# A change to a kernel

A Trainium2 kernel in Tile. Each change is traced through the code before it is run; then its result is given, and at the end why.

## The inputs

From the reference program:

~~~python
D_MODEL = 1024
BATCH = 1
SEQ = 1024
DEPTH = 1
HEAD_DIM = 64
ATTN_HEADS = 8
ATTN_WIDTH = ATTN_HEADS * HEAD_DIM
ROPE_DIM = HEAD_DIM // 4
ROPE_THETA = 500000.0
DILATED_PATTERNS = ((128, 1), (512, 4), (2048, 16))
HG_HEADS = 4
HG_EXPAND = 128
HG_VDIM = 128
HG_KDIM = HG_HEADS * HG_EXPAND
HG_WIDTH = HG_HEADS * HG_VDIM
HG_CHUNK = 64
MIX_WIDTH = ATTN_WIDTH + HG_WIDTH
IN_SIZES = (ATTN_WIDTH, ATTN_WIDTH, ATTN_WIDTH, HG_KDIM, HG_KDIM, HG_WIDTH, HG_WIDTH)
IN_COLS = sum(IN_SIZES)
D_FF = 2816
EPS = 1e-6
NEG_INF = -1e30
kernel_name = 'hymba_longnet_hgrn2_macaron_block'
_drawn_inputs = setup_inputs
def setup_inputs(seed: int = 0) -> dict:
    key = jax.random.key(seed)
    ks = jax.random.split(key, 20)
    f32 = jnp.float32
    def nrm(k, shape, fan_in):
        return jax.random.normal(k, shape, f32) * (fan_in ** -0.5)
    def gain(k, shape):
        return 1.0 + 0.02 * jax.random.normal(k, shape, f32)
    return {
        'x': jax.random.normal(ks[0], (BATCH, SEQ, D_MODEL), f32),
        'ffn1_norm': gain(ks[1], (DEPTH, D_MODEL)),
        'ffn1_w1': nrm(ks[2], (DEPTH, D_MODEL, D_FF), D_MODEL),
        'ffn1_w3': nrm(ks[3], (DEPTH, D_MODEL, D_FF), D_MODEL),
        'ffn1_w2': nrm(ks[4], (DEPTH, D_FF, D_MODEL), D_FF),
        'mix_norm': gain(ks[5], (DEPTH, D_MODEL)),
        'w_in': nrm(ks[6], (DEPTH, D_MODEL, IN_COLS), D_MODEL),
        'q_norm': gain(ks[7], (DEPTH, HEAD_DIM)),
        'k_norm': gain(ks[8], (DEPTH, HEAD_DIM)),
        'hg_lb_logits': 0.1 * jax.random.normal(ks[9], (DEPTH + 1, HG_KDIM), f32),
        'hg_out_norm': gain(ks[10], (DEPTH, HG_VDIM)),
        'w_out': nrm(ks[11], (DEPTH, MIX_WIDTH, D_MODEL), MIX_WIDTH),
        'ffn2_norm': gain(ks[12], (DEPTH, D_MODEL)),
        'ffn2_w1': nrm(ks[13], (DEPTH, D_MODEL, D_FF), D_MODEL),
        'ffn2_w3': nrm(ks[14], (DEPTH, D_MODEL, D_FF), D_MODEL),
        'ffn2_w2': nrm(ks[15], (DEPTH, D_FF, D_MODEL), D_FF),
    }
def setup_inputs(seed=0):
    import zlib
    import numpy as np
    out = dict(_drawn_inputs(seed))
    spreads = {}
    factors = {'ffn1_norm': 5.018,
     'mix_norm': 3.17,
     'q_norm': 8.0,
     'k_norm': 8.0,
     'hg_out_norm': 6.46,
     'ffn2_norm': 7.812}
    for name, (base, spread) in spreads.items():
        noise = np.random.default_rng([zlib.crc32(name.encode()), seed]).standard_normal(out[name].shape)
        drawn = base * np.exp(spread * noise) if base else spread * noise
        out[name] = __import__('jax').numpy.asarray(drawn.astype(out[name].dtype))
    for name, factor in factors.items():
        out[name] = (out[name] * factor).astype(out[name].dtype)
    return out
~~~

## The kernel

This version passes the check below. Parts that the changes do not touch are left out, as marked.

~~~python
from contextlib import ExitStack
from functools import partial
from itertools import chain
import numpy as np
import concourse.bass as bass
import concourse.tile as tile
from concourse import mybir
from concourse.masks import make_identity
from concourse._compat import with_exitstack
F32 = mybir.dt.float32
F32R = mybir.dt.float32r
I32 = mybir.dt.int32
# ... lines 13 to 16 left out
PSUM = bass.MemoryType.PSUM
DRAM = bass.MemoryType.DRAM
P = 128
S = 1024
D = 1024
FF = 2816
NT = S // P
KT = D // P
FT = FF // P
HD = 64
NPAIR = 4
HG = 4
# ... lines 29 to 32 left out
MIDDLE = """X2 X1 X0 f00 X3 f01 f10 M34 q20 me0 po0 f11 f20 q21 f21 q22 M35 M36 M37 me2 xn0 p0 me1 po1 xn1 q0 X4 M30 po2 xn2
a0 b0 M31 c0 d0 p1 q1 M32 c1 d1 M33 a1 f30 M44 f31 b1 p2 q2 q23 me3 M45 c2 d2 po3 xn3 X5 a2 M46 M47 b2
p3 a3 b3 M40 M41 M42 M43 q3 M54 M55 c3 f40 M56 f41 q24 d3 me4 po4 xn4 M57 p4 e4 q4 i4 M50 g4 f4 X6 h4 l4
m4 n4 k4 M51 M52 u4 o4 M53 f50 w4 x4 y4 f51 M64 j4 q25 X7 M65 M66 z4 M67 v4 M60 me5 po5 xn5 p5 e5 q5 f5
i5 j5 g5 h5 M61 n5 M62 k5 u5 o5 v5 l5 m5 M63 M77 f60 w5 f61 x5 q26 me6 po6 xn6 y5 M71 M75 M70 M76 p6 q6
g6 e6 f6 z5 i6 h6 M72 M74 M73 l6 m6 k6 n6 o6 w6 u6 f71 swap H00 x6 f70 q27 G01 y6 G10 v6 me7 po7 j6 A01
xn7 z6 p7 q7 G00 a00 A00 D01 e7 i7 P01 D00 P00 f7 C01 n7 S00 k7 d00 G11 o7 A10 C00 D10 g7 h7 w7 a01 l7 d01
j7 x7 P10 u7 v7 Q00 m7 Q01 a10 d10 a11 C10 A11 D11 y7 P11 z7 C11 d11 O00 O01 Q10 O10 Q11 O11"""
# ... lines 41 to 43 left out
BTAG = ("b00", "b01", "b10", "b11")
ORDEREDO = {mybir.EngineType.PE}
TEng = lambda nc: nc.vector
TAKE = (((0, 1), (1, 1), (2, 1)), ((0, 0), (1, 0), (2, 0), (3, 1)), ((3, 0), (4, 1), (5, 1), (4, 0), (6, 1)),
        ((7, 1), (5, 0), (6, 0), (7, 0)))
TPOOL = [(t, 1) for t in range(3, 8)]
HORDER = (0, 1, 2, 3, 4, 5, 6, 7, 8, 9, 10, 12, 13, 14, 11, 15)
HSEQ = "ppppppppppppppppppppppppppppppppppppppppppppppppprpprprpppprppprpppprpppprprppppprprppppprprpprprppppprppppppppppppprrpppprppppprprpppppprpppprrpprrppprprprrppprprppprprpprprppprpppppppppppppprpppppppprppprprpppppprprpprprpprrpprrprrrppprpprrprprppprpprpppprppppppppppprprpppprprpprppprppprprpprprrprrprpppprprprprprrprrprrrrpppppprpprprpprprprrppp"
ORDEREDH = {mybir.EngineType.PE}
# ... lines 53 to 66 stand in the diff
b3 q4 g4 S00 xn5 a00 c3 A00 me6 d00 p5 A10 D00 q5 i4 b1 i5 j4 q27 P00 e5 me7 D10 f5 G11 h4 e4 l4 P01 po7
d3 C00 m4 n5 xn7 a01 f4 g5 o5 Q00 C01 d01 A11 po6 k4 n4 xn6 w4 u4 p7 o4 O00 x4 p6 a10 v4 q7 e6 q6 i7
# ... lines 69 to 77 stand in the diff
ORDERED = {mybir.EngineType.PE}
CH = 64
NCH = S // CH
EPS = 1e-6
BIG = 1e30
PATTERNS = ((128, 1), (512, 4), (2048, 16))
@with_exitstack
def hymba_kernel(ctx: ExitStack, tc: tile.TileContext, a, out, stop=None):
    nc = tc.nc
    mm = nc.tensor.matmul
# ... lines 88 to 94 left out
    dram = ctx.enter_context(tc.tile_pool(name="dram", bufs=1, space=DRAM))
    xs = [[dram.tile([P, D], F32, name=f"xs{i}_{t}") for t in range(NT)] for i in range(2)]
    gd = [[[dram.tile([P, 4, n, 2 * P], F32, name=f"gd{i}_{c}_{j}") for j in range(7)] for c, n in enumerate(CHUNKS)]
          for i in range(2)]
    def pool(name, bufs=1, st=ctx, **kw):
        return st.enter_context(tc.tile_pool(name=name, bufs=bufs, reuse_waits="tile", **kw))
    def split(rhi, rlo, src, eng=None):
        nc.scalar.copy(rhi, src)
        (eng or nc.vector).tensor_sub(rlo, src, rhi.bitcast(F32))
# ... lines 104 to 107 left out
    def rms(t, x_t, junk, wk, eps=EPS):
        ss = wk.tile([P, 1], F32, tag="ss", name=f"ss{t}", bufs=2)
        nc.scalar.activation(junk, x_t, AF.Square, accum_out=ss)
        ms = wk.tile([P, 1], F32, tag="ms", name=f"ms{t}", bufs=2)
        nc.vector.tensor_scalar(ms, ss, 1.0 / D, eps, op0=ALU.mult, op1=ALU.add)
# ... lines 113 to 115 left out
    def normed(t, x_t, gain_bc, wk, bufs=2, eps=EPS):
        rstd = rms(t, x_t, wk.tile([P, D], BF16, tag="junk", name=f"junk{t}"), wk, eps)
        xn = wk.tile([P, D], F32, tag="x", name=f"xn{t}", bufs=bufs)
        nc.vector.scalar_tensor_tensor(xn, x_t, rstd, gain_bc, op0=ALU.mult, op1=ALU.mult)
# ... lines 120 to 128 left out
    def token_pieces(t, xn, cb, tmp, ps, tag, bufs):
# ... lines 130 to 134 left out
        def turn(g):
            def go():
                pt = ps.tile([P, 4, P], F32, tag=tag, name=f"pt{t}_{g}", bufs=bufs)
                for k in range(4):
                    nc.tensor.transpose(pt[:, k, :], xn()[g][:, k * P:(k + 1) * P], ident)
                v[g] = flat(pt)
# ... lines 141 to 151 left out
        else:
            t1, t2, t3, t4 = (("t", i) for i in range(4))
            r |= {"e": lambda: nc.vector.tensor_sub(temp(0), v[0], val(0, 0)),
# ... lines 155 to 161 left out
                  "u": high(4, t2), "v": low(4, t2),
                  "w": lambda: nc.gpsimd.tensor_sub(temp(3), val(1, 0), v[t2]),
                  "x": lambda: nc.gpsimd.tensor_add(v[t4], v[t4], val(1, 1)),
                  "y": high(6, t4), "z": low(6, t4)}
        return {k + str(t): f for k, f in r.items()}
    def load_gain(name, wk):
        g = wk.tile([P, D], F32, tag="gain", name=f"gain_{name}")
        nc.scalar.dma_start(g, a[name])
        return g
    def operands(pl, order):
        return {c: pl.tile([P, 4, 2, 512], F32R, name=f"cb{c}") for c in order}
    def token_side(t, xn, cb, tmp, ps, tag, bufs):
        s = t % 4
        def unit(c, j):
            return cb[c][:, s, j, :]
        def val(c, j):
            return unit(c, j).bitcast(F32)
        p1, p2 = [flat(p) for p in transposed(t, xn, ps, tag, bufs)]
        if t < 4:
            split(unit(0, 0), unit(0, 1), p1)
            split(unit(1, 0), unit(1, 1), p2)
            return
        t1, t2, t3 = (tmp(i) for i in range(3))
# ... lines 185 to 187 left out
        nc.scalar.copy(x12, p1)
        nc.vector.tensor_sub(t3, p2, x12)
        split(unit(2, 0), unit(2, 1), p2)
        nc.vector.tensor_sub(t2, p2, t1)
        split(unit(5, 0), unit(5, 1), t3, nc.gpsimd)
        split(unit(3, 0), unit(3, 1), t1, TEng(nc))
        split(unit(4, 0), unit(4, 1), t2)
        t4 = tmp(3)
        nc.gpsimd.tensor_sub(t4, val(1, 0), t2)
        nc.gpsimd.tensor_add(t4, t4, val(1, 1))
        split(unit(6, 0), unit(6, 1), t4)
    def hidden(i, cb, wa, wb, wc, go, sg, ps, nraw=4):
        w13 = a[f"ffn{i + 1}_w13"]
        raws, first, gates, whole, loads, ahead = {}, {}, {}, {}, [], {}
        waiting = []
        def load(fp, wi, c):
            r = wa.tile([P, KT, P], F32, tag="raw", name=f"raw{fp}_{wi}_{c}", bufs=nraw)
            loads.append(nc.sync.dma_start(r, w13[2 * fp + c, wi]))
            raws[fp, wi, c] = flat(r[:, 0:4, :]), flat(r[:, 4:8, :])
        def parts(src, eng=None):
            w = wa.tile([P, 2, 512], F32R, tag="w", name="wparts", bufs=4)
            split(w[:, 0, :], w[:, 1, :], src, eng)
            return w
        def product(bank, w, c, start):
            for k in range(4):
                ks = slice(k * P, k * P + P)
                for wj, bj in ((0, 0), (0, 1), (1, 0)):
                    mm(bank, w[:, wj, ks], cb[c][:, :, bj, ks], start=(start and k == 0 and (wj, bj) == (0, 0)),
                       stop=(k == 3 and wj == 1), skip_group_check=True)
        def half(n):
            return wb.tile([P, 512], F32, tag="c", name=n, bufs=NC)
        def gate(fp, r):
            if (fp, r) not in gates:
                gates[fp, r] = sg[0].tile([P, 3, 512], F32, tag=BTAG[(2 * fp + r) % 4], name=f"g{fp}_{r}")
            return gates[fp, r]
        def out(fp, wi, r, c, ap, early=False):
            if early:
                if wi == 0:
                    ahead[fp] = go.tile([P, 512], F32, tag="go", name=f"u{fp}", bufs=NGO)
# ... lines 227 to 229 left out
            if wi == 0:
                nc.scalar.activation(g, ap, AF.Silu)
            else:
                (nc.vector if (r, c) in ((0, 0), (1, 1)) else nc.gpsimd).tensor_mul(g, g, ap)
        def tail(fp):
            ch, k = PLACE[fp]
            if fp in ahead:
                nc.scalar.copy(gate(fp, 0)[:, 0, :], ahead.pop(fp))
            g = [gate(fp, r) for r in range(2)]
            v = [flat(g[r][:, 0:2, :]).rearrange("p (q e t) -> p e q t", e=2, t=P) for r in range(2)]
            a11, a21, a12, a22 = v[0][:, 0], v[0][:, 1], v[1][:, 0], v[1][:, 1]
            s1, s2 = (g[r][:, 2, :].rearrange("p (q t) -> p q t", t=P) for r in range(2))
            last = fp == FT // 2 - 1
            def emit(c, src, q0, q1):
# ... lines 244 to 250 stand in the diff
                    nc.sync.dma_start(gd[i][ch][c][:, q0:q1, k, :], w.bitcast(F32).rearrange("p q a t -> p q (a t)"))
                return put
            def sums():
                nc.gpsimd.tensor_add(s1, a21, a22)
                nc.gpsimd.tensor_sub(a21, a11, a21)
                nc.gpsimd.tensor_sub(s2, s1, a11)
            def fourth():
                nc.gpsimd.tensor_sub(s1, a12, s2)
            def both(c, src):
                return [emit(c, src, 0, 2), emit(c, src, 2, 4)] if last else [emit(c, src, 0, 4)]
            sums()
            r = []
            for c, src in ((3, s1), (0, a11), (4, s2), (5, a21)):
                r += both(c, src)
            f = both(1, a12)
            f[0] = (lambda go_on: lambda: (fourth(), go_on()))(f[0])
            r += f
            for c, src in ((6, a22), (2, s1)):
                r += both(c, src)
            return r
        def some(n=1):
            for _ in range(n):
                if waiting:
                    waiting.pop(0)()
        def begin(fp, wi):
            load(fp, wi, 0)
            whole[fp, wi] = parts(raws[fp, wi, 0][0], nc.gpsimd if (i, fp, wi) in EPOOL else None)
        def early(fp, wi):
            if (fp, wi) not in whole:
                begin(fp, wi)
            a12 = raws[fp, wi, 0][1]
            bank = ps.tile([P, 4, P], F32, tag="y", name=f"ba{fp}_{wi}", bufs=6)
            product(bank, whole.pop((fp, wi)), 0, True)
            c1 = half(f"c1{fp}_{wi}")
            nc.scalar.copy(c1, flat(bank))
            first[fp, wi] = bank, c1
            some()
            return a12, bank
        def early2(fp, wi, a12, bank):
            product(bank, parts(a12), 1, False)
            out(fp, wi, 0, 0, flat(bank))
            some()
        prepared = {}
        def prepare(fp, wi, loaded=False):
            if not loaded:
                load(fp, wi, 1)
            (a11, a12), (a21, a22) = raws[fp, wi, 0], raws.pop((fp, wi, 1))
            s1, s2, s3, s4 = (wc.tile([P, 512], F32, tag="s", name=f"s{j}", bufs=4) for j in range(4))
            nc.gpsimd.tensor_add(s1, a21, a22)
            nc.gpsimd.tensor_sub(s2, s1, a11)
            nc.gpsimd.tensor_sub(s3, a11, a21)
            nc.gpsimd.tensor_sub(s4, a12, s2)
            prepared[fp, wi] = a22, s1, s2, s3, s4
        def late(fp, wi, a12=None, defer=None):
            if (fp, wi) not in prepared:
                prepare(fp, wi)
            bank, c1 = first.pop((fp, wi))
            a22, s1, s2, s3, s4 = prepared.pop((fp, wi))
            bb = ps.tile([P, 4, P], F32, tag="y", name=f"bb{fp}_{wi}", bufs=6)
# ... lines 310 to 327 left out
            def two():
# ... lines 329 to 333 left out
            if defer is None:
                two()
                if wi == 1:
                    some(len(waiting))
                    waiting.extend(tail(fp))
# ... lines 339 to 341 left out
        def pieces(fp, wi):
            v, key = {}, f"{fp}{wi}"
            def high(n, c):
                def go():
                    v[n] = wa.tile([P, 2, 512], F32R, tag="w", name="wparts", bufs=4)
                    nc.scalar.copy(v[n][:, 0, :], raws[fp, wi, 0][c])
                return go
            def low(n, c):
                def go():
                    eng = nc.gpsimd if (i, n + key) in LPOOL else nc.vector
                    eng.tensor_sub(v[n][:, 1, :], raws[fp, wi, 0][c], v[n][:, 0, :].bitcast(F32))
                return go
            def p1():
                v["b"] = ps.tile([P, 4, P], F32, tag="y", name=f"ba{fp}_{wi}", bufs=6)
                product(v["b"], v["w"], 0, True)
            def copy():
                c1 = half(f"c1{fp}_{wi}")
                nc.scalar.copy(c1, flat(v["b"]))
                first[fp, wi] = v["b"], c1
            def p2():
                product(v["b"], v["v"], 1, False)
# ... lines 363 to 365 left out
            return {"G" + key: lambda: load(fp, wi, 0), "H" + key: lambda: load(fp, wi, 1),
                    "A" + key: high("w", 0), "D" + key: low("w", 0), "P" + key: p1, "C" + key: copy,
# ... lines 368 to 370 left out
        def rest():
            for fp in range(FT // 2):
                for wi in range(2):
                    defer = [] if (fp, wi) == (FT // 2 - 1, 1) else None
                    if (fp, wi) in begun:
                        late(fp, wi)
                    else:
                        late(fp, wi, early(fp, wi), defer)
            return defer
# ... lines 380 to 389 stand in the diff
                    b[e, d] = sg.tile([P, 3, 512], F32, tag=f"b{e}{d}", name=f"b{e}{d}_{ch}")
                b[e, d] = b[e, d][:, 0:n, :]
                nc.sync.dma_start(b[e, d], a[f"ffn{i + 1}_w2"][f0 + e:f0 + 2 * n:2, :, d * 512:d * 512 + 512]
# ... lines 393 to 399 stand in the diff
        def work(n):
# ... lines 401 to 524 stand in the diff
    cb = operands(pool("cb1", st=big), ORDER[:5])
    sx = ExitStack()
    xp = pool("xin", st=sx)
    x_in = [xp.tile([P, D], F32, name=f"x{t}") for t in range(4)]
    wa = pool("f1a", st=st, side="right")
    wc = pool("f1c", st=st, side="right")
    wb = pool("f1b", st=st, side="right")
    go_ = pool("f1g", st=st, side="right")
    sgs = []
    ps = pool("ps1", st=st, space=PSUM)
    pieces, rest = hidden(0, cb, wa, wb, wc, go_, sgs, ps, NRAW[0])
    with ExitStack() as s2:
        wk = pool("n1", st=s2, side="right")
        g1 = wk.tile([P, D], F32, tag="gain", name="g1")
        stat, todo = {}, {}
        def fetch(t):
            if t >= 4:
                x_in.append(wk.tile([P, D], F32, tag="xi", name=f"x{t}", bufs=4))
            nc.sync.dma_start(x_in[t], a["x"][t])
            if t == 0:
                nc.sync.dma_start(g1, a["ffn1_norm"])
# ... lines 546 to 548 left out
        def mean(t):
            ms = wk.tile([P, 1], F32, tag="ms", name=f"ms{t}", bufs=8)
            nc.vector.tensor_scalar(ms, stat[t], 1.0 / D, EPS, op0=ALU.mult, op1=ALU.add)
# ... lines 552 to 556 left out
        def scale(t):
            nc.vector.scalar_tensor_tensor(x_in[t], x_in[t], stat[t], g1, op0=ALU.mult, op1=ALU.mult)
        def swap():
            sx.close()
            cb.update(operands(pool("cb1b", st=big), ORDER[5:]))
        for t in range(NT):
            todo |= {k + str(t): partial(f, t) for k, f in (("X", fetch), ("q2", square), ("me", mean), ("po", power), ("xn", scale))}
            todo |= token_pieces(t, lambda t=t: halves(x_in[t]), cb,
                                 lambda i: wk.tile([P, 512], F32, tag=f"tmp{i}", name=f"t{i}", bufs=TB[i]), ps,
                                 *(("tr", 2), ("y", 6))[t % 2])
        todo["swap"] = swap
        for fp in range(2):
            for wi in range(2):
                todo |= pieces(fp, wi)
        with tc.manual_schedule(engines=ORDERED1):
            for n in START.split():
                todo.pop(n)()
    sg = pool("y1s", st=st, side="right")
# ... lines 575 to 581 stand in the diff
    so = pool("y1o", st=big)
    for c in ORDER:
        so.tile([P, 3, 2, 512], F32R, tag=f"o{c}", name=f"o{c}_")
    ac = pool("y1c", st=st, side="right")
    wk = pool("n1b", st=st, side="right")
# ... lines 587 to 598 stand in the diff
        def one():
            rstd.append(rms(t, acc, wb.tile([P, D], BF16, tag="c", name=f"junk{t}", bufs=NC), wk, 4 * EPS))
            nc.scalar.dma_start(xs[0][t], acc)
        def two():
            for hf in range(2):
                cs = slice(hf * 512, hf * 512 + 512)
# ... lines 605 to 611 stand in the diff
    for hf in range(2):
        hH.append(hp_.tile([P, KT, 512], F32R, name=f"hH{hf}"))
        hL.append(hp_.tile([P, KT, 512], F32R, name=f"hL{hf}"))
    def across(t):
        for g, pt in enumerate(transposed(t, halves(normal[t]), ps, "y", 6)):
            ks, tsl = slice(4 * g, 4 * g + 4), slice(t % 4 * P, (t % 4 + 1) * P)
            split(hH[t // 4][:, ks, tsl], hL[t // 4][:, ks, tsl], pt)
    sig = pool("sig", st=big).tile([P, 512], F32, name="sig")
    hw = []
    def begin():
        raw = wa.tile([P, KT, P], F32, tag="raw", name="hraw", bufs=NRAW[0])
        nc.sync.dma_start(raw, a["w_hg"][0])
        for c in range(2):
            hw.append(wa.tile([P, 2, 512], F32R, tag="w", name=f"hw_{c}", bufs=4))
            split(hw[c][:, 0, :], hw[c][:, 1, :], flat(raw[:, 4 * c:4 * c + 4, :]), nc.gpsimd)
    def ahead():
        u = ps.tile([P, 512], F32, tag="tr", name="pj_", bufs=2)
        for k in range(KT):
            ks = slice(k % 4 * P, (k % 4 + 1) * P)
            for wj, r in ((0, hH), (0, hL), (1, hH)):
                mm(u, hw[k // 4][:, wj, ks], r[0][:, k, :],
                   start=(k == 0 and (wj, r) == (0, hH)), stop=(k == KT - 1 and wj == 1))
        nc.scalar.activation(sig, u, AF.Sigmoid)
    with tc.manual_schedule(engines=ORDEREDT):
        for what in TAIL:
            if what == "b":
                begin()
            elif what == "p":
                ahead()
            elif what < 0:
                rest(-what)
# ... lines 643 to 680 left out
    ww = mc.enter_context(tc.tile_pool(name="ww", bufs=1, side="right", reuse_waits="tile"))
    with ExitStack() as st:
        hp = st.enter_context(tc.tile_pool(name="hg", bufs=2, side="right", reuse_waits="tile"))
        ps = st.enter_context(tc.tile_pool(name="psh", bufs=2, space=PSUM, reuse_waits="tile"))
# ... lines 685 to 691 left out
        def weights(j):
            w = []
            for c in range(2):
                raw = ww.tile([P, 4, P], F32, tag="raw", name=f"hraw{j}_{c}", bufs=3)
                last = nc.sync.dma_start(raw, a["w_hg"][j, :, 4 * c:4 * c + 4, :])
                w.append(ww.tile([P, 2, 4, P], F32R, tag="w", name=f"hw{j}_{c}", bufs=4))
                split(w[c][:, 0], w[c][:, 1], raw, nc.gpsimd if j in HPOOL else None)
            return w, last
        w0, last = weights(0)
        with tc.issue_after(last.ins):
            constants()
        def wide(n, bufs=2):
            return hp.tile([P, S], F32, tag=n, name=n, bufs=bufs)
        head = [{} for _ in range(HG)]
        def project(j):
            w = w0 if j == 0 else weights(j)[0]
            u = []
            for hf in range(2):
# ... lines 710 to 712 left out
                u.append(ps.tile([P, 512], F32, tag="pj", name=f"pj{j}_{hf}", bufs=3))
# ... lines 714 to 749 left out
        def query(h, u):
            qd = head[h]["qd"] = wide("qd")
            for c in range(2):
                cs = slice(c * 512, c * 512 + 512)
# ... lines 754 to 764 left out
        def recur(h):
# ... lines 766 to 784 left out
            def finish(half):
                r = R[half]
                sq = hp.tile([P, 512], F32, tag="sq", name=f"sq{h}_{half}", bufs=1)
                nc.scalar.activation(sq, r, AF.Square)
                yield
                pss = ps.tile([P, 512], F32, tag="m", name=f"pss{h}_{half}", bufs=3)
                mm(pss, ones, sq, start=True, stop=True)
                rs = hp.tile([P, 512], F32, tag="rs", name=f"rs{h}_{half}", bufs=3)
                nc.scalar.activation(rs, pss, AF.Sqrt, scale=1.0 / P, bias=eps_t)
                nc.vector.reciprocal(rs, rs)
                nc.vector.tensor_mul(rs, r.rearrange("p a b -> p (a b)"), rs)
                m = mixR[:, h, half * 512:half * 512 + 512]
                def gated():
                    nc.vector.scalar_tensor_tensor(m, rs, won, m, op0=ALU.mult, op1=ALU.mult)
                if "gate" in d:
                    gated()
                else:
                    d.setdefault("then", []).append(gated)
# ... lines 803 to 835 left out
        todo = {"p": chain(*(project(j) for j in HORDER)), "r": chain(*(recur(h) for h in range(HG)))}
# ... lines 837 to 844 left out
    with ExitStack() as st:
        ap = st.enter_context(tc.tile_pool(name="at", bufs=2, side="right", reuse_waits="tile"))
        ps = st.enter_context(tc.tile_pool(name="psa", bufs=2, space=PSUM, reuse_waits="tile"))
# ... lines 848 to 850 left out
                raw = ww.tile([P, 2, 384], F32, tag="raw", name=f"araw{pr}_{k}", bufs=3)
# ... lines 852 to 957 left out
        def go(g, n=1):
            for _ in range(n):
                if g is not None:
                    next(g, None)
        steps = [(pr, t) for pr in range(NPAIR) for t in range(NT)]
        weights(0)
        gc = None
        with tc.manual_schedule(engines=ORDERED):
            for i in range(len(steps) + 4):
                old = gc
                ga = stage_a(*steps[i]) if i < len(steps) else None
                gs = stage_s(*steps[i - 2]) if 2 <= i < len(steps) + 2 else None
# ... lines 970 to 972 left out
                if i == len(steps):
                    big.close()
                    cb = operands(pool("cb2", st=big), (2, 3, 4, 5))
# ... lines 976 to 987 left out
    sg = pool("y2s", st=s4, side="right")
    wk = pool("n2", st=s4, side="right")
    with ExitStack() as st:
        op = pool("po", st=st, side="right")
        ps = pool("pso", st=s5, space=PSUM)
        order = (4, 5, 6, 7, 0, 1, 2, 3)
        wo, py, xo, xn = {}, {}, {}, {}
# ... lines 995 to 998 left out
        def banks(t):
            for hf in range(2):
                py[t, hf] = ps.tile([P, 512], F32, tag="y", name=f"po{t}_{hf}", bufs=6)
        def products(t, m, order=order):
            for l, j in ((0, 0), (0, 1), (1, 0)):
                for hf in range(2):
                    mm(py[t, hf], mixed(t, m, l), wo[m][:, hf, j, :],
                       start=(m == order[0] and (l, j) == (0, 0)), stop=(m == order[-1] and l == 1))
        stat, part = {}, {}
        def fetch(t):
            xo[t] = sg.tile([P, 3, 512], F32, tag=BTAG[t % 4], name=f"xo2{t}")
            nc.sync.dma_start(flat(xo[t][:, 0:2, :]), xs[0][t])
        def total(t, hf):
            nc.vector.scalar_tensor_tensor(xo[t][:, hf, :], py[t, hf], 2.0, xo[t][:, hf, :], op0=ALU.mult, op1=ALU.add)
        def square(t):
# ... lines 1014 to 1016 left out
            nc.scalar.dma_start(xs[1][t], c)
        def mean(t):
            ms = wk.tile([P, 1], F32, tag="ms", name=f"ms{t}", bufs=8)
            nc.vector.tensor_scalar(ms, stat[t], 1.0 / D, 4 * EPS, op0=ALU.mult, op1=ALU.add)
# ... lines 1021 to 1025 left out
        def scale(t):
            if t < NT - 1:
                c = flat(xo[t][:, 0:2, :])
                xn[t] = halves(c)
                nc.vector.scalar_tensor_tensor(c, c, stat[t], g3, op0=ALU.mult, op1=ALU.mult)
                return
            xn[t] = [pools[0].tile([P, 512], F32, tag="c", name=f"xn{t}_{hf}", bufs=NC) for hf in range(2)]
            for hf in range(2):
                nc.vector.scalar_tensor_tensor(xn[t][hf], xo[t][:, hf, :], stat[t], halves(g3)[hf],
                                               op0=ALU.mult, op1=ALU.mult)
        def unit(t, m):
            o = order if t < NT - 1 else LASTM
            if m == o[0]:
                banks(t)
            products(t, m, o)
        pools = []
        def swap():
            st.close()
            wb, wa, wc, go = pools[:] = [pool(n, st=s4, side="right") for n in ("f2b", "f2a", "f2c", "f2g")]
            for _ in range(4):
                wa.tile([P, 2, 512], F32R, tag="w", name="w_", bufs=4)
            pieces, rest = hidden(1, cb, wa, wb, wc, go, [sg], ps)
            pools.append(rest)
            for fp in range(2):
                for wi in range(2):
                    part.update(pieces(fp, wi))
        part["swap"] = swap
        for t in range(NT):
            part |= {k + str(t): partial(f, t) for k, f in (("X", fetch), ("q2", square), ("me", mean), ("po", power), ("xn", scale))}
            part |= {f"f{t}{hf}": partial(total, t, hf) for hf in range(2)}
            part |= {f"M{t}{m}": partial(unit, t, m) for m in range(KT)}
            part |= token_pieces(t, lambda t=t: xn[t], cb, lambda i, t=t: (*xn[t], xo[t][:, 2, :], xn[t][0])[i], ps,
                                 *(("y", 6) if t in OTHER else ("tr", 2)))
        with tc.manual_schedule(engines=ORDEREDO):
            for t in range(3):
                banks(t)
            for n, m in enumerate(order):
                wo[m] = op.tile([P, 2, 2, 512], F32R, tag=f"w{m}", name=f"wo{m}")
                for hf in range(2):
                    if (2 * n + hf) % 3 == 0:
                        raws = sg.tile([P, 3, 512], F32, tag=("t2", "b01")[(2 * n + hf) // 3 % 2], name=f"oraw{m}_{hf}")
                    raw = raws[:, (2 * n + hf) % 3, :]
                    last = nc.sync.dma_start(raw, a["w_out"][m][:, hf * 512:hf * 512 + 512])
                    split(wo[m][:, hf, 0, :], wo[m][:, hf, 1, :], raw)
                for t in range(3):
                    products(t, m)
            cb.update(operands(pool("cb2c", st=big), (6,)))
            with tc.issue_after(last.ins):
                g3 = flat(sg.tile([P, 3, 512], F32, tag="t2", name="g3")[:, 0:2, :])
                nc.sync.dma_start(g3, a["ffn2_norm"])
        with tc.manual_schedule(engines=ORDERED1):
            for n in MIDDLE.split():
                part.pop(n)()
    wb, wa, wc, go_, rest = pools
    if stop == "ahead2":
        return
# ... lines 1082 to 1088 stand in the diff
        so = pool("y2o", st=s2)
# ... lines 1090 to 1099 stand in the diff
                def go():
                    cs = slice(hf * 512, hf * 512 + 512)
                    nc.scalar.activation(x_t[:, cs], acc[:, cs], AF.Copy, scale=0.5)
# ... lines 1103 to 1109 stand in the diff
        r = [w[0].reshape(KT, P, FT, P).transpose(2, 1, 0, 3) for w in (w1, w3)]
        return c(np.stack(r, axis=1))
    def row(v):
        return c(np.broadcast_to(v.reshape(1, -1), (P, v.size)))
    win = i["w_in"][0].reshape(KT, P, 7, 4, P)
# ... lines 1115 to 1158 left out
~~~

## The check

Each version is built for the chip and then run in the instruction-level simulator with its race detector on. The run must end, and the outputs must be finite and agree with the reference within bounds. A version can fail by a data race, a semaphore race, a deadlock, NaN or inf, wrong values, a read of memory that it has not written, or a refusal by the build. The simulator fills memory that was never written with NaN and refuses most reads of bytes that still belong to an earlier tile. Tile gives a tile its slot at its first write; tiles of one tag take their slots in the order in which the code first writes them, while other ready work may be reordered; a deadlock over slots is found when the kernel is built. The race detector takes semaphore waits and drains, with what follows from them, as order. Queue order serves between TensorE's matmuls and transposes, except in the row-tile case below; on another engine it does not order a compute instruction's write after an earlier compute instruction's read, whatever the distance. It also counts as data races, when nothing orders them, two engines on one PSUM bank and 32-partition quadrant, reads included; two matmuls from different row tiles of one tiling mode into one bank and quadrant; and two Pool instructions in which different Q7 cores both read or both write the same 16 partitions, the cores being counted from each operand's start partition. A wait on an engine's compute instruction covers its earlier compute instructions. Most reads of SBUF or PSUM bytes last written under another tensor's name are refused, padding included.

## Change 1, to the kernel above

~~~diff
--- before.py
+++ after.py
@@ -53,14 +53,11 @@
 CHUNKS = (2, 3, 3, 3)
 PLACE = [(c, k) for c, n in enumerate(CHUNKS) for k in range(n)]
 NRAW = (4, 4)
-BPOOL = ((2, 1), (2, 2))
+TURN = {0: 0, 4: 0, 3: 1, 2: 1, 5: 2, 1: 2, 6: 3}
 NC = 6
 NGO = 2
 GTAGS = ("w", "go", "w", "go", "w", "w", "raw", "raw", "raw", "raw")
 AHEAD = 8
-WORK = ((1,) * 7, (1,) * 7, (1,) * 7, (2,) * 7)
-EARLY = ((0,) * 7, (0, 1, 0, 1, 0, 1, 0), (0,) * 7, (0,) * 7)
-EQ = 1
 TB = (2, 1, 1, 1)
 START = """X0 X2 X1 q20 G01 me0 po0 q22 xn0 X3 q21 me2 p0 po2 X4 q0 xn2 a0 A01 c0 me1 H00 b0 po1 q23 d0 xn1 p2 X5 a2
 q2 me3 q24 D01 p1 po3 X6 b2 q1 c2 me4 xn3 po4 a1 G00 c1 d2 q25 p3 xn4 q3 G10 a3 swap q26 me5 d1 p4 po5 X7
@@ -69,9 +66,7 @@
 k5 P10 f6 y4 h5 u5 z4 i6 l5 v5 w5 n6 D11 Q01 C10 d10 m5 a11 k6 d11 u6 x5 e7 g6 P11 v6 f7 y5 o6 z5
 n7 j7 w6 o7 Q10 C11 h6 x6 k7 l6 j5 u7 m6 O01 y6 Q11 v7 O10 z6 g7 h7 w7 j6 l7 O11 m7 x7 y7 z7"""
 HPOOL = (0, 1)
-XADD = {(1, 1): 0, (1, 2): 1, (2, 1): 2, (2, 2): 3}
-BPOOL0 = ()
-TAIL = (0, 1, 2, "b", -1, 3, -1, -1, -1, 4, 5, "p", 7, 6)
+TAIL = (7, 6, -2, 1, 0, "b", -2, -2, 3, 2, -2, "p", -20, 5, 4)
 ORDEREDT = {mybir.EngineType.PE, mybir.EngineType.DVE, mybir.EngineType.Activation, mybir.EngineType.Pool}
 ORDEREDY = {mybir.EngineType.PE, mybir.EngineType.DVE, mybir.EngineType.Activation, mybir.EngineType.Pool}
 ORDERED1 = {mybir.EngineType.SP, mybir.EngineType.PE, mybir.EngineType.DVE, mybir.EngineType.Activation, mybir.EngineType.Pool}
@@ -244,7 +239,7 @@
                 def put():
                     n = q1 - q0
                     if last:
-                        w = wc.tile([P, n, 2, P], F32R, tag="s", name=f"go{fp}_{c}_{q0}", bufs=4)
+                        w = wb.tile([P, n, 2, P], F32R, tag="c", name=f"go{fp}_{c}_{q0}", bufs=NC)
                     else:
                         w = go.tile([P, n, 2, P], F32R, tag="go", name=f"go{fp}_{c}", bufs=NGO)
                     split(w[:, :, 0, :], w[:, :, 1, :], src[:, q0:q1, :])
@@ -380,10 +375,10 @@
         return pieces, rest
     ORDER = (0, 4, 1, 5, 3, 6, 2)
     def staging(i, sg, wa):
-        def load(ch):
+        def load(ch, blocks):
             n, f0 = CHUNKS[ch], 2 * sum(CHUNKS[:ch])
             b = {}
-            for d, e in ((0, 0), (1, 0), (1, 1), (0, 1)):
+            for e, d in blocks:
                 if ch == 0:
                     b[e, d] = wa.tile([P, 2, 512], F32, tag="raw", name=f"b{e}{d}_{ch}", bufs=NRAW[i])
                 else:
@@ -393,7 +388,11 @@
                                   .rearrange("k p d -> p k d"))
             return b
         return load
-    def back(i, b, load, sg, wa, wb, go, so, ac, ps, before, plus, last, finish):
+    BANKS = {"a": ((0, 1), {"A": (0,), (0, 0): (0, 1)}),
+             "b": ((4, 5, 6), {(0, 1): (4,), (1, 1): (4, 5), (1, 0): (4, 5, 6)}),
+             "c": ((3, 2), {(1, 1): (3,), (0, 1): (3, 2)})}
+    BANK = {c: x for x, (cs, _) in BANKS.items() for c in cs}
+    def back(i, load, sg, wa, wb, wc, go, so, ac, ps, before, fetch_x, begin_y, last, finish):
         acc = {t: ac.tile([P, D], F32, name=f"acc{i}_{t}") for t in reversed(range(NT))}
         nch = len(CHUNKS)
         todo, early = [], []
@@ -401,124 +400,144 @@
             for _ in range(n):
                 if todo:
                     todo.pop(0)[1]()
-        def prep(ch, b):
+        def sooner(n):
+            for _ in range(n):
+                if early:
+                    early.pop(0)()
+        b, t2 = {}, {}
+        def prep(ch):
             n = CHUNKS[ch]
-            (b11, b12), (b21, b22) = (b[0, 0], b[0, 1]), (b[1, 0], b[1, 1])
-            o = {}
-            t2 = sg.tile([P, 3, 512], F32, tag="t2", name=f"t2_{ch}")[:, 0:n, :]
+            t2[ch] = sg.tile([P, 3, 512], F32, tag="t2", name=f"t2_{ch}")[:, 0:n, :]
+            b11, b12, b22 = b[ch][0, 0], b[ch][0, 1], b[ch][1, 1]
             def first(k):
                 def go():
                     nc.gpsimd.tensor_sub(b12[:, k, :], b22[:, k, :], b12[:, k, :])
-                    nc.gpsimd.tensor_add(t2[:, k, :], b12[:, k, :], b11[:, k, :])
+                    nc.gpsimd.tensor_add(t2[ch][:, k, :], b12[:, k, :], b11[:, k, :])
                 return go
             early.extend(first(k) for k in range(n))
-            src = {0: b11, 4: t2, 1: b21, 5: b12, 3: b11, 6: b21, 2: b22}
-            def step(c):
-                o[c] = so.tile([P, 3, 2, 512], F32R, tag=f"o{c}", name=f"o{c}_{ch}")
-                def piece(k):
-                    def go():
-                        while early:
-                            early.pop(0)()
-                        split(o[c][:, k, 0, :], o[c][:, k, 1, :], src[c][:, k, :],
-                              nc.gpsimd if (c, k) in (BPOOL if ch else BPOOL0) else None)
-                        if c == 0:
-                            nc.gpsimd.tensor_sub(b11[:, k, :], b22[:, k, :], t2[:, k, :])
-                        elif c == 1:
-                            nc.gpsimd.tensor_sub(b21[:, k, :], b21[:, k, :], t2[:, k, :])
-                    return go
-                todo.extend(((ch, c), piece(k)) for k in range(n))
-            return o, step
-        seq = [(ch, q) for ch in range(nch) for q in range(4)]
-        parts, banks, ops, steps = {}, {}, {}, {}
+        ops = {}
+        def step(ch, c):
+            n = CHUNKS[ch]
+            b11, b22, b21 = b[ch][0, 0], b[ch][1, 1], b[ch].get((1, 0))
+            src = {0: b11, 4: t2.get(ch), 1: b21, 5: b[ch].get((0, 1)), 3: b11, 6: b21, 2: b22}[c]
+            o = ops[ch, c] = so.tile([P, 3, 2, 512], F32R, tag=f"o{c}", name=f"o{c}_{ch}")
+            def piece(k):
+                def go():
+                    if c not in (0, 1, 2):
+                        sooner(len(early))
+                    split(o[:, k, 0, :], o[:, k, 1, :], src[:, k, :])
+                    if c == 0:
+                        sooner(len(early))
+                        nc.gpsimd.tensor_sub(b11[:, k, :], b22[:, k, :], t2[ch][:, k, :])
+                    elif c == 1:
+                        nc.gpsimd.tensor_sub(b21[:, k, :], b21[:, k, :], t2[ch][:, k, :])
+                return go
+            todo.extend(((ch, c), piece(k)) for k in range(n))
+        seq = []
+        for r in range(nch + 1):
+            for q in range(4):
+                cs = [(c, r if q >= TURN[c] else r - 1) for c in ORDER]
+                seq.append((r, q, [(c, ch) for c, ch in cs if 0 <= ch < nch]))
+        flat_seq = [(q, c, ch) for r, q, cs in seq for c, ch in cs]
+        parts = {}
         def fetch(g):
-            p, j = divmod(g, 7)
-            if p < len(seq):
-                (ch, q), tag = seq[p], GTAGS[g % len(GTAGS)]
+            if g < len(flat_seq):
+                (q, c, ch), tag = flat_seq[g], GTAGS[g % len(GTAGS)]
                 n = CHUNKS[ch]
                 pl, bufs = (go, NGO) if tag == "go" else (wa, 4)
-                w = pl.tile([P, 3, 2, P], F32R, tag=tag, name=f"gp{ch}_{q}_{j}", bufs=bufs)[:, 0:n]
-                nc.sync.dma_start(w.bitcast(F32).rearrange("p k a t -> p k (a t)"), gd[i][ch][ORDER[j]][:, q])
-                parts[p, j] = w
-        def pair(p):
-            ch, q = seq[p]
-            n = CHUNKS[ch]
-            c1 = wb.tile([P, 512], F32, tag="c", name=f"yc{ch}_{q}", bufs=NC)
-            y = {(r, d): acc[2 * q + r][:, d * 512:d * 512 + 512] for r in range(2) for d in range(2)}
+                w = pl.tile([P, 3, 2, P], F32R, tag=tag, name=f"gp{ch}_{q}_{c}", bufs=bufs)[:, 0:n]
+                nc.sync.dma_start(w.bitcast(F32).rearrange("p k a t -> p k (a t)"), gd[i][ch][c][:, q])
+                parts[g] = w
+        total, xt = {}, {}
+        g = 0
+        def group(r, q, cs):
+            nonlocal g
+            have = [c for c, _ in cs]
+            y = {(e, d): acc[2 * q + e][:, d * 512:d * 512 + 512] for e in range(2) for d in range(2)}
             bank = {}
-            def product(j, x, new):
+            def add(to, x):
+                if to == "A":
+                    if (q, to) not in total:
+                        total[q, to] = wc.tile([P, 512], F32, tag="s", name=f"ya{q}", bufs=4)
+                        nc.scalar.copy(total[q, to], bank[x])
+                    else:
+                        nc.vector.tensor_add(total[q, to], bank[x], total[q, to])
+                elif (q, to) not in total:
+                    total[q, to] = True
+                    begin_y(y[to], xt.pop((2 * q + to[0], to[1])), bank[x])
+                else:
+                    nc.vector.tensor_add(y[to], bank[x], y[to])
+            for j, (c, ch) in enumerate(cs):
+                fetch(g + AHEAD)
+                x = BANK[c]
+                n = CHUNKS[ch]
+                new = x not in bank
                 if new:
-                    bank[x] = ps.tile([P, 512], F32, tag="y", name=f"y{x}{ch}_{q}", bufs=6)
-                v, c = parts.pop((p, j)), ORDER[j]
+                    bank[x] = ps.tile([P, 512], F32, tag="y", name=f"y{x}{r}_{q}", bufs=6)
                 while any(w[0] == (ch, c) for w in todo):
                     work(1)
+                v, o = parts.pop(g), ops[ch, c]
                 for k in range(n):
                     for wj, bj in ((0, 0), (0, 1), (1, 0)):
-                        mm(bank[x], v[:, k, wj, :], ops[ch][c][:, k, bj, :],
+                        mm(bank[x], v[:, k, wj, :], o[:, k, bj, :],
                            start=(new and k == 0 and (wj, bj) == (0, 0)),
                            stop=(k == n - 1 and wj == 1), skip_group_check=True)
-                if q == 3 and ch + 1 < nch:
-                    steps[ch + 1](c)
-            base = c1 if ch == 0 else None
-            def add(r, d, x, base=None):
-                nc.vector.tensor_add(y[r, d], bank[x], y[r, d] if base is None else base)
-            for j, (x, new) in enumerate((("a", True), ("b", True), ("a", False), ("b", False), ("c", True), ("b", False), ("c", False))):
-                fetch(7 * p + j + AHEAD)
-                product(j, x, new)
-                if j == 0:
-                    nc.scalar.copy(c1, bank["a"])
-                    if ch > 0:
-                        for r, d in ((0, 1), (1, 1), (1, 0)):
-                            nc.gpsimd.tensor_add(y[r, d], y[r, d], c1)
-                elif j == 1:
-                    add(0, 1, "b", base)
-                elif j == 2:
-                    if ch == 0:
-                        nc.scalar.copy(y[0, 0], bank["a"])
-                    else:
-                        add(0, 0, "a")
-                elif j == 3:
-                    add(1, 1, "b", base)
-                elif j == 4:
-                    add(1, 1, "c")
-                elif j == 5:
-                    add(1, 0, "b", base)
-                else:
-                    add(0, 1, "c")
-                for _ in range(EARLY[q][j]):
-                    if early:
-                        early.pop(0)()
-                work(WORK[q if p else 3][j])
+                g += 1
+                for to, of in BANKS[x][1].items():
+                    if [k for k in of if k in have][-1:] == [c]:
+                        add(to, x)
+                if (c, ch) == (0, nch - 1):
+                    for to in ((0, 1), (1, 1), (1, 0)):
+                        nc.gpsimd.tensor_add(y[to], y[to], total[q, "A"])
+                if (q + 1) % 4 == TURN[c] and ch + 1 < nch:
+                    step(ch + 1, c)
+                pair_hook(r, q, j)
+                sooner(1)
+                work(2 if r in (0, nch) else 1)
+        def pair_hook(r, q, j):
+            if r + 1 < nch:
+                if (q, j) == (2, 0) or (r, q, j) == (0, 1, 1):
+                    if (r, q) != (0, 2):
+                        b.setdefault(r + 1, {}).update(load(r + 1, ((0, 0), (1, 1))))
+                if (q, j) == (2, 4):
+                    b[r + 1].update(load(r + 1, ((0, 1),)))
+                if (q, j) == (3, 0):
+                    prep(r + 1)
+                if (q, j) == (3, 5):
+                    b[r + 1].update(load(r + 1, ((1, 0),)))
+        def xload(q):
+            for e in range(2):
+                for d in range(2):
+                    xt[2 * q + e, d] = fetch_x(2 * q + e, d)
         with tc.manual_schedule(engines=ORDEREDY):
-            ops[0], steps[0] = prep(0, b)
-            while early:
-                early.pop(0)()
-            for g in range(AHEAD):
-                fetch(g)
+            b[0] = load(0, ((0, 0), (0, 1), (1, 1), (1, 0)))
+            prep(0)
+            for k in range(AHEAD):
+                fetch(k)
+            sooner(len(early))
             for c in ORDER:
-                steps[0](c)
+                if TURN[c] == 0:
+                    step(0, c)
             work(4)
             before[0]()
-            work(2)
             before[1]()
-            work(8)
-            todo.extend((None, g) for g in before[2]())
-            for p, (ch, q) in enumerate(seq):
-                if q == 0:
-                    if ch + 1 < nch:
-                        b = load(ch + 1)
-                    else:
-                        last()
-                if q == EQ and ch + 1 < nch:
-                    ops[ch + 1], steps[ch + 1] = prep(ch + 1, b)
-                if (ch, q) in XADD:
-                    for t in (2 * XADD[ch, q], 2 * XADD[ch, q] + 1):
-                        for hf in range(2):
-                            cs = slice(hf * 512, hf * 512 + 512)
-                            todo.append((None, plus(t, hf, acc[t][:, cs], cs)))
-                pair(p)
-                if ch == nch - 1:
-                    two = [finish(t, acc[t]) for t in (2 * q + 1, 2 * q)]
-                    todo.extend((None, g) for gs in zip(*two) for g in gs)
+            xload(0)
+            rest = before[2]()
+            for t in (1, 2, 3):
+                for c in ORDER:
+                    if TURN[c] == t:
+                        step(0, c)
+                todo.extend((None, f) for f in rest[5 * t - 5:5 * t])
+            for r, q, cs in seq:
+                if r == 0 and q + 1 < 4:
+                    xload(q + 1)
+                if (r, q) == (nch - 1, 2):
+                    last()
+                group(r, q, cs)
+                if (r, q) == (nch - 1, 3) or r == nch:
+                    if q < 3 or r < nch:
+                        two = [finish(t, acc[t]) for t in (2 * q + 1, 2 * q)]
+                        todo.extend((None, f) for fs in zip(*two) for f in fs)
         return work
     big = ctx.enter_context(ExitStack())
     st = ctx.enter_context(ExitStack())
@@ -575,7 +594,6 @@
     sgs.append(sg)
     load = staging(0, sg, wa)
     rest1 = rest()
-    b = load(0)
     if stop == "u1":
         return
     big.close()
@@ -587,12 +605,14 @@
     g2 = []
     def gain():
         for hf in range(2):
-            g2.append(wc.tile([P, 512], F32, tag="s", name=f"g2_{hf}", bufs=4))
+            g2.append(wb.tile([P, 512], F32, tag="c", name=f"g2_{hf}", bufs=NC))
             nc.scalar.dma_start(g2[hf], a["mix_norm"][:, hf * 512:hf * 512 + 512])
-    def plus1(t, hf, acc, cs):
+    def fetch1(t, hf):
         x_t = wb.tile([P, 512], F32, tag="c", name=f"xo{t}_{hf}", bufs=NC)
-        nc.sync.dma_start(x_t, a["x"][t][:, cs])
-        return lambda: nc.vector.scalar_tensor_tensor(acc, x_t, 2.0, acc, op0=ALU.mult, op1=ALU.add)
+        nc.sync.dma_start(x_t, a["x"][t][:, hf * 512:hf * 512 + 512])
+        return x_t
+    def begin1(y, x_t, bank):
+        nc.vector.scalar_tensor_tensor(y, x_t, 2.0, bank, op0=ALU.mult, op1=ALU.add)
     def done1(t, acc):
         normal[t] = acc
         rstd = []
@@ -605,7 +625,7 @@
                 nc.vector.scalar_tensor_tensor(acc[:, cs], acc[:, cs], rstd[0], g2[hf], op0=ALU.mult, op1=ALU.mult)
         return one, two
     normal = {}
-    rest = back(0, b, load, sg, wa, wb, go_, so, ac, ps, rest1, plus1, gain, done1)
+    rest = back(0, load, sg, wa, wb, wc, go_, so, ac, ps, rest1, fetch1, begin1, gain, done1)
     big.close()
     hp_ = pool("hplain", st=big)
     hH, hL = [], []
@@ -1082,7 +1102,6 @@
     with ExitStack() as s2:
         load = staging(1, sg, wa)
         rest2 = rest()
-        b = load(0)
         if stop == "u2":
             return
         big.close()
@@ -1090,10 +1109,12 @@
         for c in ORDER:
             so.tile([P, 3, 2, 512], F32R, tag=f"o{c}", name=f"o{c}_")
         ac = pool("y2c", st=s2, side="right")
-        def plus2(t, hf, acc, cs):
+        def fetch2(t, hf):
             x_t = wb.tile([P, 512], F32, tag="c", name=f"xo{t}_{hf}", bufs=NC)
-            nc.sync.dma_start(x_t, xs[1][t][:, cs])
-            return lambda: nc.vector.tensor_add(acc, acc, x_t)
+            nc.sync.dma_start(x_t, xs[1][t][:, hf * 512:hf * 512 + 512])
+            return x_t
+        def begin2(y, x_t, bank):
+            nc.vector.tensor_add(y, bank, x_t)
         def done2(t, acc):
             x_t = sg.tile([P, D], F32, tag=BTAG[t % 4], name=f"xo{t}")
             def half(hf):
@@ -1103,7 +1124,7 @@
                     nc.sync.dma_start(out[t, :, cs], x_t[:, cs])
                 return go
             return half(1 - t % 2), half(t % 2)
-        back(1, b, load, sg, wa, wb, go_, so, ac, ps, rest2, plus2, lambda: None, done2)(4)
+        back(1, load, sg, wa, wb, wc, go_, so, ac, ps, rest2, fetch2, begin2, lambda: None, done2)(40)
 def _lay_out(i):
     c = np.ascontiguousarray
     def w13(w1, w3):
~~~

### Trace

1. The diff, in order.
 - Constants: `TURN` in; `WORK`, `EARLY`, `EQ`, `BPOOL`, `XADD`, `BPOOL0` out; `TAIL` reordered.
 - `put`: the last pair's output tiles move from `wc` tag "s" (4) to `wb` tag "c" (`NC` = 6).
 - `staging.load` takes a block list; `BANKS`/`BANK` map products to PSUM banks.
 - `back`: products skewed over q, partial total "A" in `wc` "s", x tiles fetched per q into `wb` "c", y begun from x plus bank.
 - Callers: `g2` moves to "c"; `plus*` become `fetch*` and `begin*`; the early `load(0)` calls go; the last call drains with 40.

2. Does the skewed sequence cover each product once? For r=0 the groups hold q0: 0,4; q1: 0,4,3,2; q2: 0,4,1,5,3,2; q3: all seven. r=1..3 hold seven each. r=4 holds q0: 1,5,3,6,2; q1: 1,5,6; q2: 6; q3: none. Product 6 at q0 runs at r=1..4 with ch 0..3, and product 0 at r=0..3. Every (c, q, ch) occurs once.

3. Are the sums right? Bank a gives A after 0 and (0,0) after 0+1. Bank b gives (0,1) after 4, (1,1) after 4+5, (1,0) after 4+5+6. Bank c gives (1,1) after 3 and (0,1) after 3+2. That is the old scheme. With product 5 absent, `[k for k in of if k in have][-1:]` picks 4, so the add still happens once. A is added to three blocks at `(c, ch) == (0, nch - 1)`, after its last update. At r=0, q0 product 0 begins (0,0) and product 4 begins the other three, so each y is written before it is read.

4. Does a step read blocks before they exist? At q3, j=0 `step(r+1, 0)` precedes `prep`, but `t2.get(ch)` is unused for c=0 and the piece runs in `work` after `pair_hook`. Product 4's step at j=1 finds t2. Block (1,0) arrives at (3,5), before product 1's step at q1 of the next r. Old (0,1) was last read by product 5's pieces, forced at q2 j=3, before the reload at (2,4). These close.

5. Can "raw" lock up? The ch 0 blocks hold four slots. g=6..9 also take "raw". b00 is free after product 3's pieces, b22 after product 2's and b12 after product 5's, which run in `work` by g=6. g=9 can use the slot that g=6 leaves. No cycle in a free-slot pool.

6. "s": A takes four tiles for q0..q3, held from r=0 to r=3. The outputs and `g2` that used this tag have moved to "c". Four tiles fit four slots.

7. "c" has six slots. Who uses it at r=0? `xload(0)` takes 4. Before group (0,0), `xload(1)` takes 4 more. Before group (0,1), `xload(2)` takes 4 more. The deferred output pieces take one each: `w = wb.tile([P, n, 2, P], F32R, tag="c", ... bufs=NC)`.

8. When does the first deferred piece run? CHUNKS[0] = 2, so products 0 and 4 queue 4 pieces, drained by `work(4)`. Then the queue is 3,3,2,2, five of `rest`, 1,1,5,5, five of `rest`, 6,6, four of `rest`. `tail` makes 7×2 = 14 outputs when `last`, matching the three slices of five. The lines that fill `defer` are left out, but the slices and the old `before[2]()` use agree with this list. `work` is 2 per product at r=0: g0 takes 3,3; g1 takes 2,2; g2, the first product of group (0,1), takes rest[0] and rest[1].

9. Slots at that point. q0's x tiles are all read in group (0,0) by `begin_y`: (0,0) after g0, the others after g1. So q1's four are in, and `xload(2)` gets two of its four, six in all. After g2, `add((0, 0), "a")` reads one q1 tile. That frees one slot, which the third q2 tile takes. Three q1 tiles and three q2 tiles now fill six slots, and the fourth q2 tile still waits.

10. Can rest[0] take a slot ahead of the fourth q2 tile? Tiles of one tag are first written in code order, and `xload(2)` stands before `group(0, 1)`. rest[0] is therefore behind it and needs two further slots to be freed. These can come only from q1's (0,1), (1,1), (1,0) tiles, or from q2's, which are read later still. The three q1 tiles are read by `begin_y` after product 4, g3, of group (0,1).

11. Which engine order applies? `ORDEREDY` fixes PE, DVE, Activation and Pool in code order. rest[0] is `split`: `nc.scalar.copy(rhi, src)` first writes the tile, then `(eng or nc.vector).tensor_sub(rlo, ...)` with no eng, so DVE. In DVE order this subtraction stands before the `begin_y` instructions that follow g3. It waits for the ACT copy; the copy waits for a slot; the slot waits for those later DVE instructions. SP is free to reorder, but that frees nothing, since the missing event is on DVE. The cycle closes.

12. Could `fetch1` avoid holding the slot? It calls `nc.sync.dma_start(x_t, ...)` at once inside `xload`, so the first write stands there in code order. `begin1` runs on `nc.vector`. The old code fetched x in todo pieces, each followed by its add, and held the last outputs in "s", so the two never competed. Nothing releases an x tile earlier. Had the pieces fallen after g3, all three q1 tiles would have been read and two slots would remain; rest[0] and rest[1] fall one product too soon.

13. Other places. `g2` takes two "c" slots at (3,2), after all x tiles are read and the outputs are done; `done1`'s junk tiles use the other four. `tensor_add(y, bank, x_t)` has one PSUM input on DVE, which is legal. Pool's additions of A touch SBUF only; the Trainium skill page on PSUM bars Pool only from PSUM.

14. Weighing: the arithmetic, block lifetimes and tags "s" and "raw" hold. The slot cycle on "c" in group (0,1) follows from fixed order on ACT and DVE and does not depend on timing. It would be met while the kernel is built, before any value is computed. The remaining doubt is the left-out content of `defer`. The forecast is a deadlock.

Verdict before the run: it deadlocks (chance of passing: 17 in 100).

### Result

The version deadlocked.

~~~text
DeadlockException: Deadlock detected!
Tile b00_1_3882 (needed by I-3883, InstDMACopy from kernel.py::387) is waiting for a slot of tag 'b00' of pool 'y1s' (bufs=1); all of that tag's slots are held by g10_0_3493.
Tile b01_1_4010 (needed by I-4011, InstDMACopy from kernel.py::387) is waiting for a slot of tag 'b01' of pool 'y1s' (bufs=1); all of that tag's slots are held by g10_1_3535.
Tile b11_2_4322 (needed by I-4323, InstDMACopy from kernel.py::387) is waiting for a slot of tag 'b11' of pool 'y1s' (bufs=1); all of that tag's slots are held by b11_1_3884.
Tile b10_2_4503 (needed by I-4504, InstDMACopy from kernel.py::387) is waiting for a slot of tag 'b10' of pool 'y1s' (bufs=1); all of that tag's slots are held by b10_1_4119.
Tile gp0_2_1_3810 (needed by I-3811, InstDMACopy from kernel.py::449) is waiting for a slot of tag 'raw' of pool 'f1a' (bufs=4); all of that tag's slots are held by b01_0_3743, b10_0_3747, gp0_2_0_3762, gp0_2_4_3764.
Tile xo5_1_3848 (needed by I-3849, InstDMACopy from kernel.py::612) is waiting for a slot of tag 'c' of pool 'f1b' (bufs=6); all of that tag's slots are held by xo2_1_3804, xo3_0_3806, xo3_1_3808, xo4_0_3842, xo4_1_3844, xo5_0_3846.
Tile gp0_3_5_3950 (needed by I-3951, InstDMACopy from kernel.py::449) is waiting for a slot of tag 'w' of pool 'f1a' (bufs=4); all of that tag's slots are held by gp0_1_2_3760, gp0_2_3_3850, gp0_3_0_3894, gp0_3_1_3933.
Tile gp0_0_1_4062 (needed by I-4063, InstDMACopy from kernel.py::449) is waiting for a slot of tag 'go' of pool 'f1g' (bufs=2); all of that tag's slots are held by gp0_2_2_3870, gp0_3_4_3911.
If the tiles on a line above must be live at the same time, raise bufs= for their tag or give some of them another tag.
  line 1176, in kernel: with tile.TileContext(nc) as tc:
~~~

## Trying a fix

Steps 9 to 11 found it: `xo5_1` waits on tag 'c' while `xo2_1`, `xo3_0`, `xo3_1` await `begin_y` behind rest[0] on DVE. The outputs need slots outside 'c'; tag "s" offers them, because A's fourth tile comes only after the last output.

~~~diff
--- before.py
+++ after.py
@@ -240,5 +240,5 @@
                     n = q1 - q0
                     if last:
-                        w = wb.tile([P, n, 2, P], F32R, tag="c", name=f"go{fp}_{c}_{q0}", bufs=NC)
+                        w = wc.tile([P, n, 2, P], F32R, tag="s", name=f"go{fp}_{c}_{q0}", bufs=4)
                     else:
                         w = go.tile([P, n, 2, P], F32R, tag="go", name=f"go{fp}_{c}", bufs=NGO)
~~~

At r=0 only x tiles now use "c", each q's four read before the next q's. In "s", two A tiles stand before rest[0] and a third comes among the outputs, so at least one slot circulates; each output leaves by a DMA that SP may issue freely. All 14 are queued out by the end of group (0,2), before A's fourth tile. The other waits look like followers of this cycle. A hidden fault in values or a race remains possible. Chance of passing: 83 in 100.

The patched version passed the check.

The run confirms that the build finishes and that phase 1 and phase 2, which share the one `put`, pass the check; the patched version was not run on a chip. The patch cures the fault. It gives up the change's move of the outputs to "c", and once three A tiles are live only one "s" slot is left for them. The forecast's 14 outputs rest on left-out `defer` lines, which a pass does not count.

## Why change 1 failed

The deciding rule is the check's order of first writes within a tag, plus the code's fixed engine order: `ORDEREDY` names DVE and Activation, and `work(2)` puts the first output pieces ahead of the `begin_y` calls after product 4. Before change 1 the outputs used "s", where no x tile waits. The x loads of "c" were issued when `plus(...)` was called, with only their adds queued.

On a chip. The build stops while the instructions are being ordered, so no program exists and nothing reaches a chip.

The trace in hindsight. Steps 7 to 11 decided it, with step 9 giving the exact state. One sentence of step 12 is false: "The old code fetched x in todo pieces". `plus1` issued its DMA when it was called, and only the returned add was queued. The forecast does not rest on that, since the old outputs used "s". Step 8 guessed at the left-out `defer` lines: seven products times two gives 14 pieces, while the slices allow 15. The runs support output pieces in that queue but do not settle the count. Step 5's "raw" closure fits the message, where b00 and b11 of chunk 0 are already gone; b01_0 and b10_0 remain because the pieces of products 5, 1 and 6 queue behind the stuck ones. Step 6 made room in "s" a result of moving the outputs out; the patched version shows that they also fit there beside A, each leaving its slot once it is stored. The values of steps 2 to 4, not run in the failing version, agree with the reference within the bounds in the patched version.

To carry over. When a change moves deferred writes into a tag that also holds prefetched tiles, count the slots at each deferred write, and check whether the reads that would free a slot stand behind it on an engine held in code order.
